# A change to a kernel

A Trainium2 kernel in raw Bass. Each change is traced through the code before it is run; then its result is given, and at the end why.

## The inputs

From the reference program:

~~~python
D_MODEL = 1024
BATCH = 1
SEQ = 512
DEPTH = 2
DEC_BATCH = 8
DEC_SEQ = 16
PAST_LEN = 256
CHUNK = 64
N_A_LAYERS = DEPTH // 2
N_B_LAYERS = DEPTH - N_A_LAYERS
MLSTM_INNER = 2 * D_MODEL
MLSTM_HEADS = 4
MLSTM_HEAD_DIM = MLSTM_INNER // MLSTM_HEADS
QKV_BLOCK = 4
CONV_WIDTH = 4
MLA_HEADS = 8
QK_NOPE_DIM = 128
QK_ROPE_DIM = 64
V_HEAD_DIM = 128
KV_LORA_RANK = 256
Q_LORA_RANK = 384
MLA_GATE_WIDTH = MLA_HEADS * V_HEAD_DIM
MLA_SCALE = 1.0 / math.sqrt(QK_NOPE_DIM + QK_ROPE_DIM)
ROPE_BASE = 10000.0
Q_BLOCK = 128
EPS = 1e-6
kernel_name = "yoco_mlstm_mla_stream_step"
~~~

The reference program's inputs, by name, type and shape:

~~~text
x_prompt: float32 [1, 512, 1024]
x_sample: float32 [8, 16, 1024]
state_mlstm_C: float32 [1, 8, 4, 512, 512]
state_mlstm_n: float32 [1, 8, 4, 512]
state_mlstm_m: float32 [1, 8, 4]
state_mlstm_conv: float32 [1, 8, 3, 2048]
cache_mla_ckv: float32 [8, 256, 256]
cache_mla_kpe: float32 [8, 256, 64]
a_norm_w: float32 [1, 1024]
a_w_in: float32 [1, 1024, 4096]
a_conv_w: float32 [1, 4, 2048]
a_conv_b: float32 [1, 2048]
a_w_q: float32 [1, 512, 4, 4]
a_w_k: float32 [1, 512, 4, 4]
a_w_v: float32 [1, 512, 4, 4]
a_w_gates: float32 [1, 6144, 8]
a_b_gates: float32 [1, 8]
a_outnorm_w: float32 [1, 2048]
a_skip: float32 [1, 2048]
a_w_out: float32 [1, 2048, 1024]
kv_norm_w: float32 [1024]
kv_w_dkv: float32 [1024, 320]
kv_latent_norm_w: float32 [256]
kv_w_uk: float32 [256, 8, 128]
kv_w_uv: float32 [256, 8, 128]
b_norm_w: float32 [1, 1024]
b_w_in: float32 [1, 1024, 1408]
b_q_norm_w: float32 [1, 384]
b_w_uq: float32 [1, 384, 1536]
b_w_out: float32 [1, 1024, 1024]
final_norm_w: float32 [1024]
~~~

## The kernel

This version passes the check below. Parts that the changes do not touch are left out, as marked.

~~~python
import math
from contextlib import ExitStack
import concourse.bass as bass
from concourse import mybir
F32 = mybir.dt.float32
BF16 = mybir.dt.bfloat16
ACT = mybir.ActivationFunctionType
ALU = mybir.AluOpType
AX_X = mybir.AxisListType.X
P = 128
SEQ, STREAMS, STEP, PAST = 512, 8, 16, 256
T = SEQ + STREAMS * STEP
TT = T // P
NP = SEQ // P
HALF = T // 2
# ... lines 16 to 21 left out
TAPS = 4
HIST = TAPS - 1
PROMPT_X = HIST + SEQ
XPW = PROMPT_X + STREAMS * (HIST + STEP)
G8 = 2 * HEADS
VG = P + G8
LAT, ROPE, QLORA = 256, 64, 384
RT, QT = LAT // P, QLORA // P
AH = 8
PAIRS = AH // 2
EPS = 1e-6
# ... lines 33 to 38 stand in the diff
V_CONV = 0
V_CB = V_CONV + NI * TAPS
V_ON = V_CB + NI
V_SK = V_ON + NI
# ... lines 43 to 47 left out
V_QN = V_LN + RT
V_N = V_QN + QT
# ... lines 50 to 74 left out
    def up(self, sem, step=1):
        self.tally(sem, step).k += 1
        return step
    def skip(self, sem, n=1, step=1):
        self.tally(sem, step).k += n
    def all(self, sem, ahead=0, step=1):
        t = self.tally(sem, step)
        v = t.value(ahead)
        return v if t.j is not None or v > 0 else None
    def next(self, sem, step=1):
        v = self.all(sem, 1, step)
        self.skip(sem, 1, step)
        return v
# ... lines 88 to 101 left out
def program(nc, i, o):
    with ExitStack() as ctx:
# ... lines 104 to 111 left out
        bank = [pb(f"bank_{n}", 512) for n in range(4)]
# ... lines 113 to 123 left out
        ident = sb("ident", [P, P])
        ones_f = sb("ones_f", [P, P])
# ... lines 126 to 148 left out
        def take(*dims):
            return shaped(cut(math.prod(dims)), dims)
        def take16(*dims):
            return shaped(cut(math.prod(dims) // 2).bitcast(BF16), dims)
        class Buffers:
            def __init__(self, stage, fill, free, bfill, bfree):
                def raised(what, which):
                    return {n: sem(f"{stage}_{what}_{n}") for n in which}
                self.fill, self.free = raised("work_filled", fill), raised("work_emptied", free)
                self.bfill, self.bfree = raised("bank_filled", bfill), raised("bank_emptied", bfree)
        A = Buffers("A", (0, 1), (0, 1), (0, 2), (0, 2))
# ... lines 160 to 163 left out
        E = Buffers("E", (0, 1), (0, 1), range(4), range(4))
# ... lines 165 to 270 left out
        lf, b_row, a_row, a2, wu_row, em_row, t_row = (take(T) for _ in range(7))
# ... lines 272 to 277 left out
        ckv = take(RT, T)
        kpe = take(T)
        cq = take(QT, T)
        rope_c, rope_s = take(T), take(T)
        uv = take(RT, AH * P)
        pe_raw = take(T)
        rot = take(T)
# ... lines 285 to 294 stand in the diff
        osT = take(RT, AH, STREAMS, STEP)
        q0 = top[0]
        csq = take(QT, T)
        top[0] = q0
# ... lines 299 to 305 stand in the diff
        uq = pairw[:, 0:9].rearrange("p (a b) c -> p a b c", a=3)
        uk = pairw[:, 9:13].rearrange("p (a b) c -> p a b c", a=2)
        ukt = pairw[:, 13:17].rearrange("p (a b) c -> p a b c", a=2)
        qn = [take(T) for _ in range(2)]
        kn = [take(SEQ) for _ in range(2)]
        vp = take(NP, 2 * P)
        ptm = [take(NP, SEQ) for _ in range(2)]
# ... lines 313 to 316 left out
        out_sq = [take(SEQ) for _ in range(2)]
        sample_sq = take(KD, P)
        warm = take(1)
        area[0] = xb.rearrange("p a b -> p (a b)")
        top[0] = 0
# ... lines 322 to 328 stand in the diff
        def scratch_written(eng):
            for written in (v_out, k_out, z_out):
                for s in range(2):
# ... lines 332 to 359 left out
        def _(sp):
# ... lines 361 to 372 left out
            for dst, name in [(wv_c, "wv"), (wk_c[:], "wk"), (bdmask[:], "bdmask")]:
                sp.dma_start(dst, i[name]).then_inc(base_in, c.up(base_in, 16))
            for dst, name in [(hist, "hist"), (wq_c[:], "wq"), (gqkv, "gqkv"), (ident[:], "ident")]:
                sp.dma_start(dst, i[name]).then_inc(const_in, c.up(const_in, 16))
            first_weights(2)
            first_weights(3)
            for dst, name in ((rowc[0:HEADS], "rows"), (n_t, "n0"), (bmask, "bmask"), (parity, "parity"), (later, "later"), (wq_rep, "wq_rep")):
                sp.dma_start(dst, i[name]).then_inc(misc_in, c.up(misc_in, 16))
# ... lines 381 to 402 left out
            def load_kv(h):
                op = sp.dma_start(vh.rearrange("p a b c -> p a (b c)"), chunks(v_dram, h, slice(0, SEQ)))
                op.then_inc(hv_in, 16)
                sp.dma_start(v_s[h % 2], chunks(v_dram, h, slice(SEQ, T))).then_inc(hv_in, 16)
# ... lines 407 to 413 left out
            def stage_b(h):
                for n in range(STEPS):
# ... lines 416 to 428 left out
                    if n == 1:
                        if h:
                            sp.wait_ge(y_ready, 2 * h)
                        sp.dma_start(zh, chunks(z_dram, h, slice(0, T))).then_inc(hz_in, 16)
# ... lines 433 to 442 left out
            for dst, src in ((o["s_n"], n_t), (o["p_n"], p_n), (o["m"], m_out[0:HEADS])):
                sp.dma_start(dst, src).then_inc(out_done, c.up(out_done, 16))
            for s in range(CS):
                sp.wait_ge(c_out[s], 16 * HEADS * STEPS // CS)
            for s in range(2):
# ... lines 448 to 454 stand in the diff
                    load_weight((m + 1) * SLOTS + 2 * NI + s, s, C.fill[s // 2] if s % 2 == 0 else None)
            c.rounds(KD // 2, stage_c)
            at = 2 * NI + 2 * KD + SLOTS
# ... lines 458 to 460 left out
            sp.dma_start(pairw, i["pairw"][0]).then_inc(pair_in, c.up(pair_in, 16))
# ... lines 462 to 465 left out
            sp.dma_start(o["ckv"], ckv).then_inc(out_done, c.up(out_done, 16))
            sp.wait_ge(kpe_ready, c.next(kpe_ready))
            sp.dma_start(o["kpe"], kpe[0:ROPE]).then_inc(out_done, c.up(out_done, 16))
            load_weight(at + 6, 2, Dd.fill[0])
            load_weight(at + 7, 3, Dd.fill[1])
            for p in range(PAIRS - 1):
                sp.wait_ge(pair_done, c.next(pair_done))
                sp.dma_start(pairw, i["pairw"][p + 1]).then_inc(pair_in, c.up(pair_in, 16))
                for r in range(2):
                    load_weight(at + 8 + 2 * p + r, (2 * p + r) % SLOTS, gate_mm)
            def load_keys(b):
# ... lines 477 to 479 left out
                sp.dma_start(keys[s], i["keys"][b]).then_inc(keys_in[s], c.up(keys_in[s], 16))
# ... lines 481 to 483 left out
            sp.wait_ge(E.bfill[1], PAIRS * NP)
# ... lines 485 to 499 left out
        def _(pe):
            c = Counts(pe)
            mm = nc.tensor.matmul
# ... lines 503 to 513 left out
            def sum_squares(bufs, w, sq_tiles, n):
                pe.wait_ge(bufs.free[w], c.all(bufs.free[w]))
                for k in range(n):
                    pe.wait_ge(squares, c.next(squares))
# ... lines 518 to 527 left out
            pe.wait_ge(squares_summed, c.next(squares_summed))
# ... lines 529 to 532 left out
            def stage_a(j, end=False):
                def to_tokens(n, s_of, q, src):
                    if (due := c.all(A.bfree[2 * q])) is not None:
                        pe.wait_ge(A.bfree[2 * q], due)
# ... lines 537 to 545 left out
                    last.then_inc(A.bfill[2 * q], c.up(A.bfill[2 * q]))
# ... lines 547 to 673 left out
            op.then_inc(G.bfill[0], c.up(G.bfill[0]))
            for t in range(3, TT):
                scores(0, t)
            pe.wait_ge(G.bfree[0], c.all(G.bfree[0], ahead=1))
# ... lines 678 to 828 left out
            pe.wait_ge(squares_summed, c.next(squares_summed))
            c.skip(squares, KD)
            for a in range(2):
                last = mm(bank[a][:, 0:HALF], ones_f[:], gate[:, 0, a * HALF:(a + 1) * HALF], start=True, stop=True)
            last.then_inc(G.bfill[2], c.up(G.bfill[2]))
            pe.wait_ge(C.free[1], c.all(C.free[1]))
            c.skip(root, 2)
            def weights(slot):
# ... lines 837 to 847 stand in the diff
            pe.wait_ge(normed, c.all(normed, ahead=KD))
            project(Dd, 1, weights(3), xb, KD)
            mean_square(lsq, RT)
# ... lines 851 to 854 left out
            mean_square(csq, QT)
# ... lines 856 to 858 left out
            for r in range(RT):
                last = nc.tensor.transpose(bank[0][:, r * P:(r + 1) * P], ckv[:, r, SEQ:T], ident[:])
            last.then_inc(Dd.bfill[0], c.up(Dd.bfill[0]))
            pe.wait_ge(kpe_ready, c.next(kpe_ready))
            pe.wait_ge(cq_ready, c.next(cq_ready))
            pe.wait_ge(Dd.free[0], c.all(Dd.free[0]))
            pe.wait_ge(Dd.free[1], c.all(Dd.free[1]))
# ... lines 866 to 884 stand in the diff
            out_order = iter([(t, k) for t in range(2) for k in range(KD - 2)]
                             + [(t, k) for t in range(2) for k in (KD - 2, KD - 1)]
                             + [(t, k) for t in range(2, KD) for k in range(KD)])
            def out_calls(n):
                for _ in range(n):
# ... lines 890 to 909 left out
            def stage_e(p):
# ... lines 911 to 937 left out
                def scores(t):
# ... lines 939 to 943 left out
                    for a in range(2):
                        if (due := c.all(E.bfree[a])) is not None:
                            pe.wait_ge(E.bfree[a], due)
                        mm(bank[a][:, 0:n], qn[a][:, t * P:(t + 1) * P], kn[a][:, 0:n], start=True, stop=False)
                    for a in range(2):
# ... lines 949 to 951 left out
                        op.then_inc(E.bfill[a], c.up(E.bfill[a]))
                        c.skip(E.bfree[a])
                def turn(t):
                    for a in range(2):
                        b = 2 + a
                        pe.wait_ge(prob_ready, c.next(prob_ready))
                        if (due := c.all(E.bfree[b])) is not None:
                            pe.wait_ge(E.bfree[b], due)
                        for s in range(t + 1):
                            last = nc.tensor.transpose(bank[b][:, s * P:(s + 1) * P], pexp[a][:, s * P:(s + 1) * P], ident[:])
                        last.then_inc(E.bfill[b], c.up(E.bfill[b]))
                        c.skip(E.bfree[b])
                def outputs(a):
                    pe.wait_ge(E.bfree[2 + a], c.all(E.bfree[2 + a]))
# ... lines 966 to 972 left out
                def gate_tiles(k_all):
                    for at in k_all:
# ... lines 975 to 983 left out
                        if k == KD - 1:
                            last.then_inc(gate_mm, c.up(gate_mm))
# ... lines 986 to 1004 left out
                if p == PAIRS - 1:
# ... lines 1006 to 1010 left out
            for p in range(PAIRS):
                stage_e(p)
            def sample_turn(b):
# ... lines 1014 to 1021 stand in the diff
                s = b % 2
                pe.wait_ge(E.bfree[2 + s], c.all(E.bfree[2 + s]))
                if (due := c.all(F.free[s])) is not None:
# ... lines 1025 to 1027 left out
                for r in range(RT):
                    for q in range(3):
                        lhs = keys[b % 3][:, 6 + 2 * q + r, :] if q < 2 else kv_tok[:, r * P:(r + 1) * P]
                        at = s * SEQ + r * P
                        last = mm(work[0][:, at:at + P], lhs, pts[s][:, q, :], start=q == 0, stop=q == 2)
# ... lines 1033 to 1044 left out
            for s in range(2):
                pe.wait_ge(F.free[s], c.all(F.free[s]))
                pe.wait_ge(E.bfree[s], c.all(E.bfree[s]))
            for h in range(AH):
# ... lines 1049 to 1052 left out
                if h % 4 == 3:
                    last.then_inc(E.bfill[h // 4], c.up(E.bfill[h // 4]))
            for g in range(2):
                pe.wait_ge(E.bfree[2 + g], c.all(E.bfree[2 + g]))
            for t in range(KD):
                g, at = t // 4, (t % 4) * P
                for k in range(KD):
                    if t == 0 and k % 4 == 0:
                        pe.wait_ge(E.bfree[k // 4], c.all(E.bfree[k // 4], ahead=1))
                    last = mm(bank[2 + g][:, at:at + P], out_weight(t, k), og[:, k, SEQ:T], start=k == 0, stop=k == KD - 1)
                if t % 4 == 3:
                    last.then_inc(H.bfill[2 + g], c.up(H.bfill[2 + g]))
# ... lines 1065 to 1075 left out
        def _(act):
# ... lines 1077 to 1080 left out
            for k in range(KD):
                act.wait_ge(x_in[k // 2], c.all(x_in[k // 2], ahead=1, step=16))
                nc.scalar.activation(sq[:, k, :], x_a[:, k, :], ACT.Square).then_inc(squares, c.up(squares))
# ... lines 1084 to 1090 left out
            def stage_a(j):
                for s in range(2):
# ... lines 1093 to 1107 left out
                    if (due := c.all(A.bfill[2], ahead=-1)) is not None:
                        act.wait_ge(A.bfill[2], due)
# ... lines 1110 to 1120 left out
            act.wait_ge(misc_in, c.next(misc_in, step=16))
            act.wait_ge(misc_in, c.all(misc_in, ahead=5, step=16))
# ... lines 1123 to 1131 left out
            nc.scalar.activation(t_row[R], t_row[R], ACT.Ln, bias=ones_f[R, 0:1]).then_inc(softplus, c.up(softplus))
# ... lines 1133 to 1165 left out
            act.wait_ge(G.bfree[0], c.all(G.bfree[0], ahead=1))
            act.wait_ge(cols_ready, 4)
            def weights(h):
# ... lines 1169 to 1173 left out
                for t in range(NP - 1):
                    a_s = cols[:, 0, t, h:h + 1]
                    raised = exp_ready if t == NP - 2 else act_own
                    op = nc.scalar.activation(pt[:, OFF[t] + P:OFF[t] + WID[t]], mbw[:, (t + 1) * P:SEQ],
                                              ACT.Exp, bias=a_s, scale=-1.0)
                    op.then_inc(raised, c.up(raised))
# ... lines 1180 to 1195 left out
            def turned(h, t):
# ... lines 1197 to 1199 left out
                for q in range(KH):
                    raised = turn_out if q == KH - 1 else act_own
# ... lines 1202 to 1204 left out
                    op.then_inc(raised, c.up(raised))
# ... lines 1206 to 1237 left out
            def stage_c(m):
                for s in range(2):
                    act.wait_ge(C.free[s], c.next(C.free[s]))
                    op = nc.scalar.activation(gate[:, m * 2 + s, :], x1[:, m * 2 + s, :], ACT.Square)
                    op.then_inc(squares, c.up(squares))
            c.rounds(KD // 2, stage_c)
            def latent(n):
# ... lines 1245 to 1247 left out
                if n < RT:
                    nc.scalar.activation(lsq[:, n, :], ckv[:, n, :], ACT.Square).then_inc(squares, c.up(squares))
            def query(n):
# ... lines 1251 to 1255 left out
                nc.scalar.activation(csq[:, n, :], cq[:, n, :], ACT.Square).then_inc(squares, c.up(squares))
# ... lines 1257 to 1278 left out
            act.wait_ge(Dd.bfill[0], c.next(Dd.bfill[0]))
            nc.scalar.activation(kv_tok, bank[0][:, 0:LAT], ACT.Copy).then_inc(tok_ready, c.up(tok_ready))
            def exponentials(bufs, b, out, n):
                act.wait_ge(max_ready, c.next(max_ready))
                op = nc.scalar.activation(out, bank[b][:, 0:n], ACT.Exp, bias=nmx[:, b:b + 1], scale=ASCALE,
                                          accum_out=rsum[:, b:b + 1])
                op.then_inc(bufs.bfree[b], c.up(bufs.bfree[b]))
            def stage_e(p):
                for w, dst in ((0, pe_raw), (1, qn[0]), (0, qn[1])):
                    act.wait_ge(E.fill[w], c.next(E.fill[w]))
                    nc.scalar.activation(two(dst), halves(work[w]), ACT.Copy).then_inc(E.free[w], c.up(E.free[w]))
# ... lines 1290 to 1294 left out
                def keep_gate(r):
                    if p == PAIRS - 1:
                        return
                    act.wait_ge(gate_mm, c.next(gate_mm))
# ... lines 1299 to 1304 left out
                def turned(t):
                    for a in range(2):
                        b = 2 + a
                        act.wait_ge(E.bfill[b], c.next(E.bfill[b]))
                        op = nc.scalar.activation(ptm[a][:, 0:t + 1, t * P:(t + 1) * P],
                                                  bank[b][:, 0:(t + 1) * P].rearrange("p (a b) -> p a b", b=P), ACT.Copy)
                        op.then_inc(E.bfree[b], c.up(E.bfree[b]))
# ... lines 1312 to 1324 left out
            def sample_queries(b):
                if b == 0:
                    act.wait_ge(E.free[1], 3 * PAIRS)
                op = nc.scalar.activation(qb[b % 2], qs[:, :, b].rearrange("p a h t -> p a (h t)"), ACT.Copy)
                op.then_inc(qb_ready, c.up(qb_ready))
            def sample_turned(b):
# ... lines 1331 to 1333 left out
                act.wait_ge(E.bfill[2 + s], c.next(E.bfill[2 + s]))
                op = nc.scalar.activation(pts[s].rearrange("p a b -> p (a b)"), bank[2 + s][:, 0:3 * P], ACT.Copy)
                op.then_inc(E.bfree[2 + s], c.up(E.bfree[2 + s]))
                c.skip(F.fill[s])
            def square_out(t):
                act.wait_ge(O.free[t % 2], c.next(O.free[t % 2]))
                if t > 2:
                    act.wait_ge(out_summed, t - 2)
                dst = out_sq[t % 2] if t else out_sum
# ... lines 1343 to 1352 stand in the diff
                    nc.scalar.activation(warm, eps_t[:], ACT.Sqrt).then_inc(act_own, c.up(act_own))
                sample_turned(b)
                for t in out_after.get(b, ()):
                    square_out(t)
# ... lines 1357 to 1361 left out
            for g in range(2):
                act.wait_ge(H.bfree[2 + g], c.next(H.bfree[2 + g]))
                tiles = slice(4 * g, 4 * g + 4)
                op = nc.scalar.activation(sample_sq[:, tiles, :], x1[:, tiles, SEQ:T], ACT.Square)
# ... lines 1366 to 1370 left out
        def _(dve):
            c = Counts(dve)
            v = nc.vector
            def invert(out):
                dve.wait_ge(root, c.next(root))
                v.reciprocal(out, out).then_inc(dve_own, c.up(dve_own))
# ... lines 1377 to 1384 left out
            def add_square(k):
                dve.wait_ge(squares, c.next(squares))
                raised = squares_summed if k == KD - 1 else dve_own
                op = v.tensor_tensor(sq[:, 0, :], sq[:, 0, :], sq[:, k, :], ALU.add)
                op.then_inc(raised, c.up(raised))
# ... lines 1390 to 1419 left out
            def stage_a(j):
                for s in range(2):
                    n = j * 2 + s
                    if (due := c.all(A.bfill[0], ahead=-1)) is not None:
                        dve.wait_ge(A.bfill[0], due)
# ... lines 1425 to 1437 left out
                    for tap in range(1, TAPS):
# ... lines 1439 to 1442 left out
                        raised = conv_done if tap == TAPS - 1 else dve_own
                        op = v.scalar_tensor_tensor(a1, x_streams(s, tap), w, a1, ALU.mult, ALU.add)
                        op.then_inc(raised, c.up(raised))
# ... lines 1446 to 1453 left out
                    for q, (slot, ready, out) in enumerate(((vs, vs_ready, v_out), (ks, ks_ready, k_out))):
                        dve.wait_ge(A.bfill[2 * q], c.next(A.bfill[2 * q]))
# ... lines 1456 to 1460 left out
                        for m, (t, b) in enumerate(parts):
                            raised = ready if m else dve_own
                            v.tensor_copy(slot[s][:, t, :], b[:, :, 0:P]).then_inc(raised, c.up(raised))
                        dve.wait_ge(dve_own, c.all(dve_own))
                        if (due := c.all(A.bfree[0])) is not None:
                            dve.wait_ge(A.bfree[0], due)
                        if (due := c.all(A.bfree[2])) is not None:
                            dve.wait_ge(A.bfree[2], due)
                        for m, (t, b) in enumerate(parts):
                            raised = A.bfree[2 * q] if m else dve_own
                            op = v.tensor_tensor(gacc[:, t, :], gacc[:, t, :], b[:, :, P:VG], ALU.add)
                            op.then_inc(raised, c.up(raised))
# ... lines 1473 to 1479 left out
            dve.wait_ge(misc_in, c.next(misc_in, step=16))
            dve.wait_ge(misc_in, c.all(misc_in, ahead=5, step=16))
# ... lines 1482 to 1487 left out
            def keep_k(h):
                for j in range(KQ):
                    if vector_keeps(h, j):
                        q, a = divmod(j, 2)
                        dve.wait_ge(proj_mm, key_place(h, j))
                        v.tensor_copy(k_t[:, q, a * HALF:(a + 1) * HALF], keys_at(h, j)).then_inc(k_kept, 1)
# ... lines 1494 to 1499 left out
            v.tensor_tensor_scan(b_row[R], keep, lf[R], 0.0, ALU.mult, ALU.add).then_inc(dve_own, c.up(dve_own))
# ... lines 1501 to 1508 left out
            v.tensor_tensor_scan(m_row[R], reset, a2[R], FAR, ALU.add, ALU.max).then_inc(dve_own, c.up(dve_own))
# ... lines 1510 to 1521 left out
            v.tensor_tensor(em_row[R], b_row[R], m_row[R], ALU.add).then_inc(exp_args, c.up(exp_args))
            def select_row(out, row, h, raised):
                own_head = rowc[R, R_ONEH + h:R_ONEH + h + 1]
                v.tensor_scalar(out[R], row[R], own_head, None, ALU.mult).then_inc(raised, c.up(raised))
# ... lines 1526 to 1539 left out
            dve.wait_ge(G.bfill[0], c.next(G.bfill[0]))
# ... lines 1541 to 1545 left out
            op.then_inc(G.bfree[0], c.up(G.bfree[0]))
            dve.wait_ge(dve_own, c.all(dve_own))
            dve.wait_ge(G.bfree[0], c.all(G.bfree[0]))
# ... lines 1549 to 1567 left out
            def stream_queries(h):
                dve.wait_ge(q_out, (KH + 1) * (h + 1))
                dve.wait_ge(dve_own, c.all(dve_own))
                for par in range(2):
                    raised = qm_ready if par else dve_own
                    op = v.tensor_tensor(qm[:, :, par, :], q_t,
                                         wpar[:, par, :].unsqueeze(1).to_broadcast([P, KH, P]), ALU.mult)
                    op.then_inc(raised, c.up(raised))
            def weight_args(h):
                if h:
                    dve.wait_ge(pv_mm, TT * h - 1)
                for t in range(TT):
                    raised = dmax_ready if t == TT - 1 else dve_own
                    op = v.scalar_tensor_tensor(pt[:, OFF[t]:OFF[t] + P], mbw[:, t * P:(t + 1) * P],
                                                cols[:, 0, t, h:h + 1], later[:, t // NP, :], ALU.max, ALU.add)
                    op.then_inc(raised, c.up(raised))
# ... lines 1584 to 1594 left out
            def statistics(h, t):
# ... lines 1596 to 1599 left out
                if t == NP:
# ... lines 1601 to 1604 left out
                    v.tensor_tensor(nq[:, 1:2], nq[:, 0:1], den, ALU.add).then_inc(dve_own, c.up(dve_own))
# ... lines 1606 to 1612 left out
                v.reciprocal(own[:, 2:3], own[:, 1:2]).then_inc(dve_own, c.up(dve_own))
# ... lines 1614 to 1637 left out
            def add_skip(h, part, tile):
                dve.wait_ge(turn_out, TT * h + tile + 1)
                for q in range(KH):
                    n = h * KH + q
                    raised = y_added if q == KH - 1 else dve_own
                    v.scalar_tensor_tensor(h_t[:, q, part], xc[:, n, part], vec[:, V_SK + n:V_SK + n + 1],
                                           h_t[:, q, part], ALU.mult, ALU.add).then_inc(raised, c.up(raised))
# ... lines 1645 to 1687 left out
            def stage_c(m):
                for s in range(2):
# ... lines 1690 to 1692 left out
                    v.tensor_tensor(x, x, halves(work[s]), ALU.add).then_inc(C.free[s], c.up(C.free[s]))
# ... lines 1694 to 1698 left out
            for n, dst in enumerate((ckv[:, 0, :], ckv[:, 1, :], pe_raw)):
                w = n % 2
                dve.wait_ge(Dd.fill[w], c.next(Dd.fill[w]))
                op = v.tensor_tensor(two(dst), halves(work[w]), two(rstd[:]), ALU.mult)
                op.then_inc(Dd.free[w], c.up(Dd.free[w]))
                for k in range(4 * n, min(4 * n + 4, KD)):
                    scale_norm(xb, x1, V_BN, rstd[:], k, normed)
# ... lines 1706 to 1712 stand in the diff
                v.tensor_tensor(rot, rot, rope_s, ALU.mult).then_inc(dve_own, c.up(dve_own))
                dve.wait_ge(dve_own, c.all(dve_own))
                v.tensor_tensor(out, out, rot, ALU.add).then_inc(done, c.up(done))
            rotate(kpe, kpe_ready)
            invert(qrstd)
            for k in range(QT):
                scale_norm(cq, cq, V_QN, qrstd, k, cq_ready if k == QT - 1 else dve_own)
            def row_max(bufs, b, n, hide=False):
                dve.wait_ge(bufs.bfill[b], c.next(bufs.bfill[b]))
                if hide:
                    unseen = bank[b][0:ROPE, n - ROPE:n]
                    v.tensor_scalar(unseen, unseen, FAR, None, ALU.add).then_inc(dve_own, c.up(dve_own))
                    dve.wait_ge(dve_own, c.all(dve_own))
                v.reduce_max(mx[:, b:b + 1], bank[b][:, 0:n], AX_X).then_inc(dve_own, c.up(dve_own))
                dve.wait_ge(dve_own, c.all(dve_own))
                op = v.tensor_scalar(nmx[:, b:b + 1], mx[:, b:b + 1], -ASCALE, None, ALU.mult)
                op.then_inc(max_ready, c.up(max_ready))
            def probabilities(bufs, b, rows):
                dve.wait_ge(bufs.bfree[b], c.next(bufs.bfree[b]))
# ... lines 1732 to 1737 stand in the diff
                rotate(qpe, qpe_ready)
                dve.wait_ge(qpe_ready, c.all(qpe_ready))
                if p == 0:
                    dve.wait_ge(masks_ready, c.next(masks_ready))
                for a, rows in enumerate((slice(0, ROPE), slice(ROPE, P))):
# ... lines 1743 to 1751 left out
                for n in range(4):
                    a, r = divmod(n, RT)
                    raised = (pair_done, dve_own, dve_own, E.free[1])[n]
                    op = v.tensor_copy(qs[:, r, :, p * 2 + a, :], own_tiles(work[1][:, n * P:(n + 1) * P]))
                    op.then_inc(raised, c.up(raised))
# ... lines 1757 to 1766 left out
                for t in range(NP):
                    n = (t + 1) * P
                    for a in range(2):
                        row_max(E, a, n, hide=True)
# ... lines 1771 to 1777 stand in the diff
                stage_e(p)
            def add_out(t):
                w = t % 2
                dve.wait_ge(O.fill[w], c.next(O.fill[w]))
                x = x1[:, t, 0:SEQ]
                op = v.tensor_tensor(x, x, work[1][:, w * SEQ:(w + 1) * SEQ], ALU.add)
                op.then_inc(O.free[w], c.up(O.free[w]))
            def keep_sample(b):
                s = b % 2
                dve.wait_ge(F.fill[s], c.next(F.fill[s]))
# ... lines 1788 to 1797 stand in the diff
            add_out(KD - 2)
            keep_sample(STREAMS - 1)
            add_out(KD - 1)
            for g in range(2):
                dve.wait_ge(E.bfill[g], c.next(E.bfill[g]))
                tiles = slice(4 * g, 4 * g + 4)
                op = v.tensor_tensor(og[:, tiles, SEQ:T], bank[g][:, :].rearrange("p (a b) -> p a b", b=P),
                                                 gate[:, tiles, SEQ:T], ALU.mult)
                op.then_inc(E.bfree[g], c.up(E.bfree[g]))
            def add_sample(g):
                dve.wait_ge(H.bfill[2 + g], c.next(H.bfill[2 + g]))
                x = x1[:, 4 * g:4 * g + 4, SEQ:T]
                op = v.tensor_tensor(x, x, bank[2 + g][:, :].rearrange("p (a b) -> p a b", b=P), ALU.add)
                op.then_inc(H.bfree[2 + g], c.up(H.bfree[2 + g]))
            def finish(k, part, done):
# ... lines 1813 to 1817 left out
            v.reciprocal(rstd[:, prompt], rstd[:, prompt]).then_inc(dve_own, c.up(dve_own))
# ... lines 1819 to 1826 left out
            v.reciprocal(rstd[:, sample], rstd[:, sample]).then_inc(dve_own, c.up(dve_own))
# ... lines 1828 to 1831 left out
        def _(pool):
            c = Counts(pool)
            g = nc.gpsimd
            g.memset(eps_t[:], EPS).then_inc(pool_own, c.up(pool_own))
            g.memset(ones_f[:], 1.0).then_inc(ones_ready, c.up(ones_ready))
            pool.wait_ge(base_in, c.all(base_in, ahead=3, step=16))
            g.tensor_scalar(wk_s[:], wk_c[:], KSCALE, None, ALU.mult).then_inc(pool_own, c.up(pool_own))
            pool.wait_ge(pool_own, c.all(pool_own))
            for n in range(NI):
                for q, w in enumerate((wv_c, wk_s[:, 0:NI])):
                    op = g.tensor_tensor(basis[:, q, n, 0:P].rearrange("p (a b) -> p a b", b=4), bdmask[:],
                                         w[:, n].unsqueeze(1).to_broadcast([P, 32, 4]), ALU.mult)
                    raised = basis_ready if q else pool_own
                    op.then_inc(raised, c.up(raised))
            pool.wait_ge(misc_in, 16 * 6)
            pool.wait_ge(pool_own, c.all(pool_own))
            g.tensor_tensor(wqk, wq_rep, wk_s[:, 0:NI].unsqueeze(2).to_broadcast([P, NI, 4, 4]),
                            ALU.mult).then_inc(pool_own, c.up(pool_own))
            pool.wait_ge(pool_own, c.all(pool_own))
            g.tensor_tensor(wqk[:, :, :, 0:2], wqk[:, :, :, 0:2], wqk[:, :, :, 2:4],
                            ALU.add).then_inc(pool_own, c.up(pool_own))
            pool.wait_ge(pool_own, c.all(pool_own))
            pool.wait_ge(basis_ready, NI)
            g.tensor_tensor(wk_s[:, 0:NI], wqk[:, :, :, 0], wqk[:, :, :, 1], ALU.add).then_inc(pool_own, c.up(pool_own))
            pool.wait_ge(pool_own, c.all(pool_own))
            def stage_a(j):
                for s in range(2):
                    n = j * 2 + s
                    pool.wait_ge(tap0, c.next(tap0))
                    g.tensor_copy(tails[:, n, 0, :], xin[s][:, SEQ:PROMPT_X]).then_inc(pool_own, c.up(pool_own))
# ... lines 1862 to 1867 left out
            def head_basis(h):
                if h:
                    pool.wait_ge(proj_mm, PROJ * h)
                for n, (out, w) in enumerate(((bdk, wk_s), (bdq, wq_c))):
                    for q in range(KH):
                        raised = bd_ready if n == 1 and q == KH - 1 else pool_own
                        op = g.tensor_tensor(out[:, q, :].rearrange("p (a b) -> p a b", b=4), bdmask[:],
                                             w[:, h * KH + q, :].unsqueeze(1).to_broadcast([P, 32, 4]), ALU.mult)
                        op.then_inc(raised, c.up(raised))
            def inverse_root(h, t):
                own = tiny[:, t]
                pool.wait_ge(var_ready, TT * h + t + 1)
                g.tensor_tensor(own[:, 4:5], own[:, 3:4], half_neg, ALU.pow).then_inc(pool_own, c.up(pool_own))
                pool.wait_ge(pool_own, c.all(pool_own))
                g.tensor_tensor(own[:, 5:6], own[:, 4:5], own[:, 2:3], ALU.mult).then_inc(pool_own, c.up(pool_own))
                pool.wait_ge(pool_own, c.all(pool_own))
                op = g.tensor_scalar(own[:, 6:7], mv[:, t, 0:1], own[:, 5:6], -1.0, ALU.mult, ALU.mult)
                op.then_inc(pow_ready, 1)
            def add_k(h, t):
# ... lines 1887 to 1889 left out
                else:
                    pool.wait_ge(pool_own, c.all(pool_own))
                    first = kwsum
                raised = kwsum_ready if t == NP - 1 else pool_own
                g.tensor_tensor(kwsum, first, kh[:, :, t, :], ALU.add).then_inc(raised, c.up(raised))
            def gated(h, part, n):
                pool.wait_ge(hz_in, 16 * (h + 1))
                pool.wait_ge(y_added, 2 * h + n)
                tiles = slice(h * KH, (h + 1) * KH)
# ... lines 1899 to 1902 left out
            for h in range(HEADS):
# ... lines 1904 to 1914 left out
                gated(h, slice(0, SEQ), 1)
                inverse_root(h, NP)
            gated(HEADS - 1, slice(SEQ, T), 2)
            c.skip(squares, KD)
            pool.wait_ge(squares, c.next(squares))
            c.skip(squares_summed)
            for k in range(1, KD):
                pool.wait_ge(squares, c.next(squares))
                raised = squares_summed if k == KD - 1 else pool_own
# ... lines 1924 to 1941 stand in the diff
            for p in range(PAIRS):
                pool.wait_ge(E.free[0], 6 * p + 1)
                swap_halves()
            pool.wait_ge(out_squared, c.next(out_squared))
            for t in range(1, KD):
                pool.wait_ge(out_squared, c.next(out_squared))
                op = g.tensor_tensor(out_sum, out_sum, out_sq[t % 2], ALU.add)
                op.then_inc(out_summed, c.up(out_summed))
                pool.wait_ge(out_summed, c.all(out_summed))
def _tiles(a, k):
    return a.reshape(k, P, -1).transpose(1, 0, 2)
def _lay_out(np, x):
    f = np.float32
    at = lambda name: np.asarray(x[name])
    tokens = np.concatenate([at("x_prompt").reshape(SEQ, D), at("x_sample").reshape(STREAMS * STEP, D)])
# ... lines 1957 to 1985 left out
    stream_of = token // STEP
    after = token[:, None] > token[None, :]
# ... lines 1988 to 1996 left out
    pos = np.concatenate([np.arange(SEQ), PAST + np.tile(np.arange(STEP), STREAMS)]).astype(f)
    inv = f(10000.0) ** (-np.arange(half, dtype=f) / f(half))
    ang = (pos[None, :] * inv[:, None]).astype(f)
    cos = np.tile(np.cos(ang), (4, 1)).astype(f)
    sin = np.tile(np.concatenate([-np.sin(ang), np.sin(ang)]), (2, 1)).astype(f)
    uq = at("b_w_uq")[0].reshape(QT, P, PAIRS, 2, P + ROPE)
    nope = uq[..., :P].transpose(2, 1, 3, 0, 4)
    rope = uq[..., P:].transpose(2, 1, 0, 3, 4).reshape(PAIRS, P, 1, QT, P)
    uk = at("kv_w_uk")
    uk_a = uk.reshape(RT, P, PAIRS, 2, P).transpose(2, 1, 3, 0, 4)
    uk_t = uk.transpose(2, 1, 0).reshape(P, PAIRS, 2, RT, P).transpose(1, 0, 2, 3, 4)
    pairw = np.concatenate([np.concatenate([rope, nope], axis=2).reshape(PAIRS, P, 9, P),
                            uk_a.reshape(PAIRS, P, 4, P), uk_t.reshape(PAIRS, P, 4, P)], axis=2)
    ckv_c, kpe_c = at("cache_mla_ckv"), at("cache_mla_kpe")
    keys_t = ckv_c.transpose(0, 2, 1).reshape(STREAMS, RT, P, 2, P).transpose(0, 2, 1, 3, 4).reshape(STREAMS, P, 4, P)
# ... lines 2012 to 2024 stand in the diff
        "s_c": (HEADS * STEPS, P, 4, HD), "p_c": (HEADS * KH, P, HD), "s_n": (P, HEADS, KH, STREAMS),
        "p_n": (P, HEADS, KH), "m": (HEADS, 1 + STREAMS)}
def kernel(**inputs):
    import numpy as np
# ... lines 2029 to 2031 left out
    arrays = {f"in_{n}": np.ascontiguousarray(a) for n, a in _lay_out(np, inputs).items()}
    i = {n[3:]: nc.dram_tensor(n, a.shape, mybir.dt.from_np(a.dtype), kind="ExternalInput").ap()
# ... lines 2034 to 2037 left out
    y, ckv, kpe, conv, s_c, p_c, s_n, p_n, m = (np.asarray(r[f"out_{n}"]) for n in
                                                ("y", "ckv", "kpe", "conv", "s_c", "p_c", "s_n", "p_n", "m"))
    y = y.transpose(2, 1, 0).reshape(T, D)
    ckv = ckv.transpose(2, 1, 0).reshape(T, LAT)
    kpe = kpe.T
# ... lines 2043 to 2053 left out
~~~

## The check

Each version is built for the chip and then run in the instruction-level simulator with its race detector on. The run must end, and the outputs must be finite and agree with the reference within bounds. A version can fail by a data race, a semaphore race, a deadlock, NaN or inf, wrong values, a read of memory that it has not written, or a refusal by the build. The simulator fills memory that was never written with NaN and refuses most reads of bytes that still belong to an earlier tile. The race detector takes semaphore waits and drains, with what follows from them, as order. Queue order serves between TensorE's matmuls and transposes, except in the row-tile case below; on another engine it does not order a compute instruction's write after an earlier compute instruction's read, whatever the distance. It also counts as data races, when nothing orders them, two engines on one PSUM bank and 32-partition quadrant, reads included; two matmuls from different row tiles of one tiling mode into one bank and quadrant; and two Pool instructions in which different Q7 cores both read or both write the same 16 partitions, the cores being counted from each operand's start partition. A wait on an engine's compute instruction covers its earlier compute instructions. Most reads of SBUF or PSUM bytes last written under another tensor's name are refused, padding included.

## Change 1, to the kernel above

~~~diff
--- before.py
+++ after.py
@@ -33,6 +33,7 @@
 KSCALE = float(HD) ** -0.5
 ASCALE = float(128 + ROPE) ** -0.5
 FAR = -1e30
+OWN = PAST + STEP
 SLOTS = 4
 CS = 4
 STEPS = 2 * KH
@@ -285,10 +286,8 @@
         lsq = take(QT, T)
         kv_tok = take(LAT)
         lrstd, qrstd = take(T), take(T)
-        ones16 = take16(P)
-        own_keys = take16(STREAMS, P)
-        mask_rows = take(STREAMS * P)
         pexp = [take(SEQ) for _ in range(2)]
+        keys_c = take(10, P)
         k0 = top[0]
         xk = take(KD, T)
         top[0] = k0
@@ -299,7 +298,6 @@
         qs = take(3, STREAMS, AH, STEP)
         assert top[0] == k0 + KD * T
         mx, nmx, rsum, rinv = take(2), take(2), take(2), take(2)
-        keys_c = take(10, P)
         area[0] = xc[:].rearrange("p a b -> p (a b)")
         top[0] = 0
         pairw = take(17, P)
@@ -322,7 +320,8 @@
         keys = [take(10, P) for _ in range(2)] + [keys_c]
         qb = [take(3, P) for _ in range(2)]
         pts = [take(3, P) for _ in range(2)]
-        pexp_f = [take(3 * P) for _ in range(2)]
+        pexp_f = [take(OWN) for _ in range(2)]
+        own_pad = [take(2 * P - STEP) for _ in range(2)]
         def leave(c):
             c.eng.drain().then_inc(stage_left, 1)
             c.eng.wait_ge(stage_left, 4)
@@ -448,7 +447,7 @@
                 sp.wait_ge(cp_out[s], 16 * HEADS * KH // 2)
             sp.wait_ge(out_done, c.all(out_done, step=16))
             sp.wait_ge(y_ready, 2 * HEADS)
-            for dst, name in ((rope_c, "cos"), (rope_s, "sin"), (uv, "uv"), (mask_rows[0:1], "masks")):
+            for dst, name in ((rope_c, "cos"), (rope_s, "sin"), (uv, "uv")):
                 sp.dma_start(dst, i[name]).then_inc(misc_in, c.up(misc_in, 16))
             def stage_c(m):
                 for s in range(SLOTS):
@@ -837,11 +836,11 @@
                 pe.wait_ge(w_in[slot], c.next(w_in[slot], step=16))
                 return lambda k: ring[:, slot, k, :]
             def mean_square(sq_tiles, n):
-                for k in range(n):
-                    pe.wait_ge(squares, c.next(squares))
-                    for a in range(2):
-                        last = mm(bank[a][:, 0:HALF], ones_f[:], sq_tiles[:, k, a * HALF:(a + 1) * HALF],
-                                  start=k == 0, stop=k == n - 1)
+                pe.wait_ge(squares_summed, c.next(squares_summed))
+                c.skip(squares, n)
+                for a in range(2):
+                    last = mm(bank[a][:, 0:HALF], ones_f[:], sq_tiles[:, 0, a * HALF:(a + 1) * HALF],
+                              start=True, stop=True)
                 last.then_inc(G.bfill[3], c.up(G.bfill[3]))
             project(Dd, 1, weights(1), xk, KD)
             project(Dd, 0, weights(2), xk, KD)
@@ -866,19 +865,17 @@
             def sample_scores(b):
                 s = b % 2
                 own = keys[b % 3]
-                if b == 0:
-                    pe.wait_ge(masks_ready, c.next(masks_ready))
                 pe.wait_ge(keys_in[b % 3], c.next(keys_in[b % 3], step=16))
                 pe.wait_ge(qb_ready, c.next(qb_ready))
                 pe.wait_ge(E.bfree[s], c.all(E.bfree[s]))
                 for r in range(RT):
                     mm(bank[s][:, 0:PAST], qb[s][:, r, :], own[:, 2 * r:2 * r + 2, :], start=r == 0, stop=False)
                 mm(bank[s][:, 0:PAST], qb[s][:, 2, :], own[:, 4:6, :], start=False, stop=True)
+                mine = slice(SEQ + b * STEP, SEQ + (b + 1) * STEP)
                 for r in range(RT):
-                    mm(bank[s][:, PAST:PAST + P], qb[s][:, r, :], ckv[:, r, SEQ:T], start=r == 0, stop=False)
-                mm(bank[s][:, PAST:PAST + P], qb[s][:, 2, :], kpe[:, SEQ:T], start=False, stop=False)
-                mm(bank[s][:, PAST:PAST + P], ones16[0:1, :], own_keys[0:1, b, :],
-                                    start=False, stop=True).then_inc(E.bfill[s], c.up(E.bfill[s]))
+                    mm(bank[s][:, PAST:OWN], qb[s][:, r, :], ckv[:, r, mine], start=r == 0, stop=False)
+                mm(bank[s][:, PAST:OWN], qb[s][:, 2, :], kpe[:, mine],
+                   start=False, stop=True).then_inc(E.bfill[s], c.up(E.bfill[s]))
                 c.skip(E.bfree[s])
             def out_weight(t, k):
                 return ring[:, (2 + t) % SLOTS, k, :] if t < SLOTS else out_w[:, t - SLOTS, k, :]
@@ -1014,8 +1011,9 @@
                 s = b % 2
                 pe.wait_ge(prob_ready, c.next(prob_ready))
                 pe.wait_ge(E.bfree[2 + s], c.all(E.bfree[2 + s]))
-                for q in range(3):
-                    last = nc.tensor.transpose(bank[2 + s][:, q * P:(q + 1) * P], pexp_f[s][:, q * P:(q + 1) * P], ident[:])
+                at = (STREAMS - 1 - b) * STEP
+                for q, part in enumerate((pexp_f[s][:, 0:P], pexp_f[s][:, P:2 * P], own_pad[s][:, at:at + P])):
+                    last = nc.tensor.transpose(bank[2 + s][:, q * P:(q + 1) * P], part, ident[:])
                 last.then_inc(E.bfill[2 + s], c.up(E.bfill[2 + s]))
                 c.skip(E.bfree[2 + s])
             def sample_outputs(b):
@@ -1343,10 +1341,10 @@
                 nc.scalar.activation(dst, x1[:, t, 0:SEQ], ACT.Square).then_inc(out_squared, c.up(out_squared))
             for p in range(PAIRS):
                 stage_e(p)
-            exponentials(E, 0, pexp_f[0], 3 * P)
+            exponentials(E, 0, pexp_f[0], OWN)
             for b in range(STREAMS):
                 if b + 1 < STREAMS:
-                    exponentials(E, (b + 1) % 2, pexp_f[(b + 1) % 2], 3 * P)
+                    exponentials(E, (b + 1) % 2, pexp_f[(b + 1) % 2], OWN)
                 if b + 2 < STREAMS:
                     sample_queries(b + 2)
                 if b == STREAMS - 1:
@@ -1706,7 +1704,7 @@
             invert(lrstd)
             for k in range(RT):
                 scale_norm(ckv, ckv, V_LN, lrstd, k, lat_ready if k == RT - 1 else dve_own)
-            dve.wait_ge(misc_in, 16 * 10)
+            dve.wait_ge(misc_in, 16 * 9)
             def rotate(out, done):
                 v.tensor_tensor(out, pe_raw, rope_c, ALU.mult).then_inc(dve_own, c.up(dve_own))
                 dve.wait_ge(rope_swapped, c.next(rope_swapped))
@@ -1732,6 +1730,14 @@
                 v.reciprocal(rinv[:, b:b + 1], rsum[:, b:b + 1]).then_inc(dve_own, c.up(dve_own))
                 dve.wait_ge(dve_own, c.all(dve_own))
                 v.tensor_scalar(rows, rows, rinv[:, b:b + 1], None, ALU.mult).then_inc(prob_ready, c.up(prob_ready))
+            def own_probabilities(s):
+                dve.wait_ge(E.bfree[s], c.next(E.bfree[s]))
+                v.reciprocal(rinv[:, s:s + 1], rsum[:, s:s + 1]).then_inc(dve_own, c.up(dve_own))
+                dve.wait_ge(dve_own, c.all(dve_own))
+                for n, (dst, part) in enumerate(((own_pad[s][:, P - STEP:P], slice(PAST, OWN)), (pexp_f[s][:, 0:PAST], slice(0, PAST)))):
+                    raised = prob_ready if n else dve_own
+                    op = v.tensor_scalar(dst, pexp_f[s][:, part], rinv[:, s:s + 1], None, ALU.mult)
+                    op.then_inc(raised, c.up(raised))
             def stage_e(p):
                 c.skip(E.fill[0])
                 dve.wait_ge(E.free[0], 6 * p + 1)
@@ -1771,7 +1777,7 @@
                     for a in range(2):
                         probabilities(E, a, pexp[a][:, 0:n])
                 if p == PAIRS - 1:
-                    row_max(E, 0, 3 * P)
+                    row_max(E, 0, OWN)
                 outputs(0)
                 outputs(1)
             for p in range(PAIRS):
@@ -1788,10 +1794,14 @@
                 op = v.tensor_copy(osT[:, :, :, b, :],
                                    work[0][:, s * SEQ:s * SEQ + LAT].rearrange("p (a h t) -> p a h t", a=RT, t=STEP))
                 op.then_inc(F.free[s], c.up(F.free[s]))
-            probabilities(E, 0, pexp_f[0])
+            dve.wait_ge(gate_mm, 2 * (PAIRS - 1))
+            for s in range(2):
+                v.memset(own_pad[s], 0.0).then_inc(dve_own, c.up(dve_own))
+            dve.wait_ge(dve_own, c.all(dve_own))
+            own_probabilities(0)
             for b in range(STREAMS - 1):
-                row_max(E, (b + 1) % 2, 3 * P)
-                probabilities(E, (b + 1) % 2, pexp_f[(b + 1) % 2])
+                row_max(E, (b + 1) % 2, OWN)
+                own_probabilities((b + 1) % 2)
                 for t in out_after.get(b, ()):
                     add_out(t)
                 keep_sample(b)
@@ -1924,18 +1934,23 @@
                 g.tensor_tensor(gate[:, 0, :], gate[:, 0, :], gate[:, k, :], ALU.add).then_inc(raised, c.up(raised))
                 if k < KD - 1:
                     pool.wait_ge(pool_own, c.all(pool_own))
-            pool.wait_ge(misc_in, 16 * 10)
-            op = g.tensor_copy(own_keys[0:1].rearrange("p a b -> p (a b)"), mask_rows[0:1])
-            op.then_inc(pool_own, c.up(pool_own))
-            g.memset(ones16[0:1], 1.0).then_inc(pool_own, c.up(pool_own))
             def swap_halves():
                 for n in range(4):
                     raised = rope_swapped if n == 3 else pool_own
                     if n:
                         pool.wait_ge(pool_own, c.all(pool_own))
                     g.tensor_copy(rot[swapped(n)], pe_raw[32 * n:32 * n + 32]).then_inc(raised, c.up(raised))
+            def sum_pairs(tiles, n):
+                pool.wait_ge(squares, c.next(squares))
+                for k in range(1, n):
+                    pool.wait_ge(squares, c.next(squares))
+                    raised = squares_summed if k == n - 1 else pool_own
+                    g.tensor_tensor(tiles[:, 0, :], tiles[:, 0, :], tiles[:, k, :], ALU.add).then_inc(raised, c.up(raised))
+                    pool.wait_ge(raised, c.all(raised))
+            sum_pairs(lsq, RT)
             pool.wait_ge(Dd.free[0], KD // 2 + 2)
             swap_halves()
+            sum_pairs(csq, QT)
             pool.wait_ge(kpe_ready, c.next(kpe_ready))
             g.memset(qs[:, 2], 0.0).then_inc(masks_ready, c.up(masks_ready))
             pool.wait_ge(masks_ready, c.all(masks_ready))
@@ -2012,13 +2027,11 @@
     kpe_t = np.concatenate([kpe_c, kpe_c], axis=2).transpose(0, 2, 1).reshape(STREAMS, P, 2, P)
     by_token = ckv_c.reshape(STREAMS, 2, P, RT, P).transpose(0, 2, 1, 3, 4).reshape(STREAMS, P, 4, P)
     keys = np.concatenate([keys_t, kpe_t, by_token], axis=2)
-    own_keys = np.where(stream_of[None, :] == np.arange(STREAMS)[:, None], 0.0, FAR)
-    masks = own_keys.reshape(1, -1).astype(f)
     return {
         "x": _tiles(tokens.T, KD), "stream": stream, "vec": vec, "wq": padded(compact("a_w_q")), "wq_rep": wq_rep,
         "wk": padded(compact("a_w_k")), "wv": compact("a_w_v"), "gqkv": gqkv, "hist": hist, "rows": rows,
         "later": later, "parity": parity, "bmask": bmask, "c0": c0, "n0": n0, "cos": cos, "sin": sin,
-        "uv": _tiles(at("kv_w_uv").reshape(LAT, AH * P), RT), "pairw": pairw, "keys": keys, "masks": masks, "ident": np.eye(P, dtype=f),
+        "uv": _tiles(at("kv_w_uv").reshape(LAT, AH * P), RT), "pairw": pairw, "keys": keys, "ident": np.eye(P, dtype=f),
         "bdmask": (np.arange(32)[None, :, None] == (token // 4)[:, None, None]).astype(f) * np.ones((1, 1, 4), f),
     }
 _OUT = {"y": (P, KD, T), "ckv": (P, RT, T), "kpe": (ROPE, T), "conv": (P, NI, 1 + STREAMS, HIST),
~~~

### Trace

1. The diff, hunk by hunk.
- `OWN = PAST + STEP` = 272.
- `ones16`, `own_keys` and `mask_rows` are dropped; `keys_c` (10×128 fp32) moves ahead of `k0`, so `xk`, `csq`, `qs`, `mx..rinv` shift.
- `pexp_f` shrinks to 272 columns; `own_pad` (2×240) is new in the `xb` area.
- SP: one `misc_in` DMA fewer.
- PE `mean_square`: waits `squares_summed`, one matmul per half on tile 0 into `bank[0]`, `bank[1]`.
- PE `sample_scores`: the `masks_ready` wait goes; own scores are 16 columns wide.
- PE `sample_turn`: the third transpose reads a window of `own_pad[s]`.
- ACT and DVE: width `OWN` for exponentials and `row_max`.
- DVE: `misc_in` 160 → 144; `own_probabilities`; a `gate_mm` wait and memsets of `own_pad`.
- Pool: the mask copy and its `misc_in` wait go; `sum_pairs` on `lsq` and `csq` is new.
- Host: `masks` is removed.

2. `misc_in`. Six loads early, then three: 9×16 = 144, which matches the new DVE wait and is the full count. The old Pool wait of 160 goes with the removed block. It ordered Pool after SP's `y_ready` wait; the later Pool writes still follow the `squares` waits of stage C.

3. `squares` counts on Pool. It skips KD = 8, takes 1 + 7, and stands at 16. ACT raises 8 in the opening, 8 in `stage_c`, then RT = 2 in `latent` (17, 18) and QT = 3 in `query` (19, 20, 21). `sum_pairs(lsq, 2)` waits 17, 18 and adds once. `sum_pairs(csq, 3)` waits 19, 20, adds, waits its own `pool_own`, waits 21, adds. Each in-place add is fenced by `pool.wait_ge(raised, c.all(raised))`. All operands start at partition 0, so every Q7 core keeps its 16 partitions.

4. `squares_summed`. DVE raises 1; Pool has `c.skip(squares_summed)`, raises 2 in the gate sum, 3 for `lsq`, 4 for `csq`. PE calls `c.next` at the two earlier places (1, 2), then 3 and 4 in `mean_square`. The values agree. The gate sum's last add has no self-wait, but the next add touches `lsq`, not `gate`, and raises the same semaphore from the same engine.

5. Can the new Pool order form a cycle? Pool: `lsq` sum, `Dd.free[0]` ≥ 6, swap, `csq` sum, `kpe_ready`. The `lsq` squares need DVE's first two `Dd.free` raises, which need no Pool work after the gate sum. `csq` squares need PE's query projections; `mean_square(csq, QT)` precedes the `ckv` transposes and `pe.wait_ge(kpe_ready, ...)`. `kpe_ready` needs `rope_swapped`, raised before `sum_pairs(csq)`, and `root` from the `lsq` mean. DVE's `invert(qrstd)` comes after `rotate(kpe, kpe_ready)`. The ACT order of `latent`, `query` and the roots is left out. The printed lines close no loop.

6. `csq` aliases other storage (`top[0] = q0`, then `qs = take(3, ...)`). Pool's adds on `csq` precede `g.memset(qs[:, 2], 0.0)`, with a self-wait between. But PE's read of `csq[:, 0]` follows the last add. `csq` is 3×640 floats from `q0`; `qs` is 3×8×8×16 = 3072 floats, and `qs[:, 2]` spans 2048..3071 from its start. Whether anything is taken between `q0` and `qs` sits at the hunk edge; if `qs` starts at `q0`, the memset misses 0..1919, and a later start moves it further off. The assert `top[0] == k0 + KD * T` gives 5120 = `osT` 2048 + `qs` 3072, so `qs` does start at `q0` and the ranges are disjoint. DVE's writes to `qs[:, r]` come after `invert(qrstd)`, hence after PE's read.

7. The removed `masks_ready` wait on PE. `sample_scores` reads `qb[s]`, written by ACT from `qs` after `act.wait_ge(E.free[1], 3 * PAIRS)`. DVE raises `E.free[1]` in its `qs` copies, after `dve.wait_ge(masks_ready, ...)` at `p == 0`. The chain Pool memset → DVE → ACT → `qb_ready` → PE holds for the first raise. Pool lines after its `masks_ready` self-wait lie past the hunk's edge.

8. Space and the `keys_c` move. Removed: 64 + 512 + 1024 = 1600 floats; `keys_c` was already in this area, so the total falls by 1600. `keys_c` now lies over bytes that held `mask_rows` and `pexp`, and `pexp`, `xk`, `qs` shift. Does the `keys[2]` load meet a live user? Its new bytes belong to no other tile of this stage, only to earlier-stage tiles cut from the same area. The waits in `load_keys` are left out. `xk` moves by −1600 + 1280 = −320 floats; its writer and the tiles of stage B and C under it are left out too. In `xb` (8×640 = 5120 floats if fp32): 2560 + 768 + 768 = 4096, then old 768 = 4864, new 544 + 480 = 1024, total 5120. It fits exactly under that size; the declaration of `xb` is left out.

9. `own_pad` memset against readers of `xb`. Floats 4640..5119 fall in `xb` tile 7 (4480..5119). Readers: the `project` calls on `xb` and `gate_tiles`. `gate_mm` is raised at `k == KD - 1`; ACT's `keep_gate` returns for the last pair, so it consumes 2×3 = 6 raises. SP's `load_weight(..., gate_mm)` runs 3×2 times as well. Is 6 the total? The gate has 8 tiles; SP loads `at + 6` and `at + 7` first, then six more behind `gate_mm`. If those eight are all gate weights, the last two tiles are raises 7 and 8, or are handled in another way for `p == PAIRS - 1`. Those PE lines are left out. The memset stands after DVE's whole `stage_e(3)`, including `outputs(1)`, which waits on PE work late in that pair, and a wait on an engine's compute instruction covers its earlier compute instructions. The passing code also has ACT write `qb`, `pexp_f[0]` and SP write `keys` into `xb` before this point, which requires `xb` to be dead by then; the new `pexp_f[0]` (4096..4367) lies inside the old one. Nothing printed shows a later reader.

10. `own_probabilities(s)`. It waits `E.bfree[s]` as `probabilities` did, reads 256..271 into `own_pad[s][:, 112:128]`, scales 0..255 in place, and raises `prob_ready` once on the second op, which covers the first. Is the write for stream b+2 ordered after PE's transpose for stream b? ACT's exponentials for b+2 follow `sample_turned(b)`: in trip b+1 of the ACT loop, after trip b waited `E.bfill[2 + s]`. DVE then waits the `E.bfree[s]` raised by that exponential. The chain closes it, and it also orders ACT's overwrite of `pexp_f[s]` after DVE's reads through `prob_ready`.

11. Window arithmetic. b = 0: `at` = 112, window 112..239, data at offset 0. b = 3: `at` = 64, offset 48. b = 7: `at` = 0, offset 112. Offset is 16b, the rows of `kv_tok` for stream b; the rest is memset zero. All windows lie within 240.

12. PSUM. `bank[s][:, 256:272]` starts a second group after the first has finished; the Trainium skill, PSUM — Partial Sum Buffer, states that `first_mm` clears bits and keeps data. `row_max` and the exponentials read 0..271, all written. `mine` for b = 7 is 624..639. The old mask kept exactly these 16 keys, so values agree.

13. Weighing. Counts, windows and chains close on the printed lines, and no fault is certain. The riskiest new access is the `own_pad` memset over `xb` tile 7, closed by `dve.wait_ge(gate_mm, 2 * (PAIRS - 1))` and its place after `stage_e`. Next come the shifted `keys_c` and `xk`, whose ordering lines are left out; a fault there would be a data race. The forecast is a pass.

Verdict before the run: it passes the check (chance of passing: 66 in 100).

### Result

The version failed with a data race.

~~~text
RaceCondition: Serialization hazard (Pool instruction with Q7 core 0 reading SBUF partitions 96-111 then Pool instruction with Q7 core 6 reading SBUF partitions 96-111): the earlier instruction is Pool instruction #215 and engine Pool is only synchronized with Pool instructions through #214 when the current instruction issues; two Q7 cores both reading, or both writing, the same 16 SBUF partitions at the same time can corrupt data and hang the Pool engine (seen on trn2 hardware). Make the Pool engine wait for the earlier instruction's completion before it issues the current one.
Earlier instruction:
I-5979 :  PL TensorCopy wait:S[pool_own]>=122 out=[dt.float32@arena_set+2389632:[[36976, 32], [1, 640]]] in=[dt.float32@arena_set+3572224:[[36976, 32], [1, 640]]]  update:S[rope_swapped]++1
Current instruction:
I-5982 :  PL TensorTensor wait:S[squares]>=20 out=[dt.float32@arena_set+31616:[[36976, 128], [1, 640]]] in=[dt.float32@arena_set+31616:[[36976, 128], [1, 640]], dt.float32@arena_set+32256:[[36976, 128], [1, 640]]] op=AluOpType.add  update:S[pool_own]++1
~~~

## Trying a fix

The earlier instruction, I-5979, is the last copy of `swap_halves`: it reads `pe_raw[96:128]` and raises `rope_swapped`. Its input offset 3572224 is 96 × 36976 + 22528, so it starts at partition 96 and Q7 core 0 reads 96-111. The current one, I-5982, is the first add of `sum_pairs(csq, QT)`, on 128 partitions from 0, where core 6 reads 96-111. Between them Pool waits only for `squares` 19 and 20, ACT raises that do not follow the copy. Copies 0 to 2 are covered by `pool_own`, copy 3 by nothing. The change's new call `sum_pairs(csq, QT)` set this off; before it, `kpe_ready` stood there, which DVE raises after waiting for `rope_swapped`. A repair can make Pool wait for its own `rope_swapped` raise. Placed at this call, it leaves the later swaps alone. The sum of `lsq` already ends with its own wait.

~~~diff
--- before.py
+++ after.py
@@ -1951,4 +1951,5 @@
             pool.wait_ge(Dd.free[0], KD // 2 + 2)
             swap_halves()
+            pool.wait_ge(rope_swapped, c.all(rope_swapped))
             sum_pairs(csq, QT)
             pool.wait_ge(kpe_ready, c.next(kpe_ready))
~~~

The new wait is for 1, which copy 3 raises itself, so it cannot close a cycle and covers all four copies before any `csq` add. Pool makes the next `rope_swapped` raise only after this wait, so DVE's counts and the semaphore order hold. No space changes. The remaining risk is a race that this fault hid, in the `own_pad` memset over `xb` or in the shifted `keys_c` and `xk`, whose ordering lines are partly left out. A pass is the likelier outcome. Chance of passing: 82 in 100.

The patched version passed the check.

The run confirms that ordering the last copy of `swap_halves` before the first `csq` add closes the race, and that no second fault was hidden behind it in this check; the patched version was not run on a chip. The patch cures the fault. It gives up only the overlap between that copy and the add, and keeps all of change 1. The printed code shows no other place to mend.

## Why change 1 failed

The rule comes from the check's description: different Q7 cores may not both read, or both write, the same 16 partitions unordered, with cores counted from each operand's start partition, even if the bytes differ. Before the change, the `kpe_ready` wait ordered the Pool instruction that then came next, the memset of `qs[:, 2]`, after the copies through DVE.

The message says the pattern can corrupt data and hang Pool on trn2. The Trainium skill, GPSIMD Engine Reference, states that consecutive Pool instructions are no barrier between cores.

The trace in hindsight. Step 3 closed the Pool check with "All operands start at partition 0, so every Q7 core keeps its 16 partitions." That looked only at the adds among themselves and assumed that their neighbours were alike. Step 5 listed the order "swap, `csq` sum, `kpe_ready`" but asked only about a cycle. The start partition in `pe_raw[32 * n:32 * n + 32]`, the choice `raised = rope_swapped if n == 3` and the check's rule on cores were all printed. Step 13's "Counts, windows and chains close on the printed lines" was therefore false, and its forecast of a pass fell with it. Step 6 is right about the self-wait between the `csq` adds and the memset, but it did not ask what preceded the first add. The `own_pad` memset and the `keys_c` move, which step 13 ranked as the riskiest, stand unchanged in the patched version, which passed.

To carry over. When a Pool instruction is inserted next to others, compare the start partitions of their inputs, and of their outputs. If different Q7 cores would both read, or both write, the same 16 partitions, check that Pool waits, directly or through another engine, for the earlier instruction to complete before it issues the later one. Look for an existing wait that the insertion now precedes.
